# A change to a kernel

A Trainium2 kernel in Tile. Each change is traced through the code before it is run; then its result is given, and at the end why.

## The inputs

From the reference program:

~~~python
D_MODEL = 1024
BATCH = 1
SEQ = 256
DEPTH = 2
LRU_WIDTH = D_MODEL // 2
LRU_BLOCKS = 8
LRU_BLOCK = LRU_WIDTH // LRU_BLOCKS
CONV_WIDTH = 4
LRU_C = 8.0
RET_HEADS = 8
RET_DIM = 64
RET_WIDTH = RET_HEADS * RET_DIM
RET_CHUNK = 128
RET_THETA = 10000.0
AB_IN = 2 * LRU_WIDTH + 4 * RET_WIDTH
AB_OUT = LRU_WIDTH + RET_WIDTH
NSA_HEADS = 16
NSA_KV_GROUPS = 4
NSA_HEAD_DIM = 64
NSA_REP = NSA_HEADS // NSA_KV_GROUPS
KV_WIDTH = NSA_KV_GROUPS * NSA_HEAD_DIM
CMP_LEN = 32
CMP_STRIDE = 16
SLC_LEN = 64
SLC_TOPK = 16
WINDOW = 512
NSA_QBLOCK = 32
ROPE_THETA = 500000.0
ROT_DIM = NSA_HEAD_DIM // 4
NSA_IN = NSA_HEADS * NSA_HEAD_DIM + 6 * KV_WIDTH + 3 * NSA_HEADS
FFN_HIDDEN = ((8 * D_MODEL // 3 + 255) // 256) * 256
EPS = 1e-6
NEG = -1e30
BIG = 1e30
N_EVEN = (DEPTH + 1) // 2
N_ODD = DEPTH // 2
GRID_W = 64
CTX_LEN = 256
HEAD_DIM = 64
BRANCH_W = 256
N_BRANCH = 4
A_Q_HEADS = 4
A_KV_HEADS = 2
D_Q_HEADS = 4
D_KV_HEADS = 2
FNET_GROUPS = 4
SGU_GROUPS = 4
GROUP_W = 64
def setup_inputs(seed=0):
    out = dict(first_inputs(seed))
    for name, value in second_inputs(seed + 1).items():
        if name != "x":
            out[name + "_2"] = value
    return out
def setup_inputs(seed=0):
    import zlib
    import numpy as np
    out = dict(_drawn_inputs(seed))
    spreads = {}
    factors = {'attn_norm': 4.966,
     'conv_b': 2.922,
     'gate_a_b': 8.0,
     'gate_x_b': 8.0,
     'cmp_pe_k': 8.0,
     'cmp_pe_v': 32.118,
     'ffn_norm': 5.9,
     'final_norm': 5.69,
     'ctx_2': 4.615,
     'norm_w_2': 8.0,
     'b_ada_2': 3.622,
     'qn_a_2': 8.0,
     'kn_a_2': 8.0,
     'qn_d_2': 8.0,
     'kn_d_2': 8.0,
     'sink_d_2': 8.0,
     'b_sp_2': 8.0,
     'b_merge_2': 8.0}
    for name, (base, spread) in spreads.items():
        noise = np.random.default_rng([zlib.crc32(name.encode()), seed]).standard_normal(out[name].shape)
        drawn = base * np.exp(spread * noise) if base else spread * noise
        out[name] = jnp.asarray(drawn.astype(out[name].dtype))
    for name, factor in factors.items():
        out[name] = (out[name] * factor).astype(out[name].dtype)
    return out
~~~

## The kernel

This version passes the check below. Parts that the changes do not touch are left out, as marked.

~~~python
from contextlib import ExitStack, contextmanager, nullcontext
from itertools import chain
import numpy as np
import concourse.bass as bass
import concourse.tile as tile
from concourse import mybir
from concourse._compat import with_exitstack
FT = mybir.dt.float32
FR = mybir.dt.float32r
AF = mybir.ActivationFunctionType
OP = mybir.AluOpType
AX = mybir.AxisListType
PSUM = bass.MemoryType.PSUM
D = 1024
S = 256
# ... lines 16 to 27 left out
def _tables():
# ... lines 29 to 59 left out
    cc, sc = _cs(ac)
# ... lines 61 to 115 left out
def weight_plan(w):
# ... lines 117 to 139 left out
    def layer2(l, order, ahead):
        wi = w["w_in_2"][l]
        mg = _f(w["w_merge_2"][l])
        br = w["w_br_2"][l].copy()
        for r in (0, 1):
            br[r] = br[r][_hcols(HEADS2)]
        br = br.reshape(8, 128, 8, 128).transpose(2, 1, 0, 3)
# ... lines 147 to 217 left out
def _pack(d, axis):
    at, o = {}, 0
    for k, v in d.items():
        at[k] = (o, v.shape[axis])
# ... lines 222 to 230 left out
class Weights:
    def __init__(self, los, tc, big, raw, pair, src, plan, ahead=0):
        self.los, self.tc, self.nc, self.big, self.raw, self.pair, self.src, self.plan = los, tc, tc.nc, big, raw, pair, src, plan
        self.ahead, self.ready, self.slots, self.k, self.stash = ahead, [], [], 0, {}
        self.off = 0
        self.at = 0
    def keep(self, name, tags):
        at = [k for k in range(self.at, len(self.plan)) if self.plan[k][0] == name]
        self.stash.update(zip(at, tags))
    def load(self, name):
        n, w = self.plan[self.at]
        assert n == name, (n, name, self.at)
        t = self.raw.tile([128, 1024], FT, name="raw", tag="raw")
        self.nc.sync.dma_start(t[:, :w], self.src[self.off:self.off + 128 * w].rearrange("(p n) -> p n", p=128))
        self.off += 128 * w
        self.at += 1
        return t[:, :w]
    def piece(self, name, last=False):
        while len(self.ready) <= (0 if last else self.ahead) and self.at < len(self.plan):
            self.ready.append((self.plan[self.at][0], self.parts()))
        n, p = self.ready.pop(0)
        assert n == name, (n, name, self.at)
        return p
    def parts(self):
        src = self.load(self.plan[self.at][0])
        w = src.shape[1]
        self.k += 1
        tag = self.slots[self.k % len(self.slots)] if self.slots else self.stash.pop(self.at - 1, None)
# ... lines 259 to 262 left out
            hi = self.pair.tile([128, 1024], FR, name="whi", tag="whi")[:, :w]
            lo = self.pair.tile([128, 1024], FR, name="wlo", tag="wlo")[:, :w]
        self.nc.scalar.activation(hi, src, AF.Copy)
        self.los.append(self.nc.vector.tensor_sub(lo, src, hi).ins)
        return hi, lo
@with_exitstack
def kernel_body(ctx: ExitStack, tc: tile.TileContext, x_in, ctx_in, wmain, wctx, wada, params, rows, tabs, out,
# ... lines 270 to 272 left out
    cst = ctx.enter_context(tc.tile_pool(name="cst", bufs=1))
    raw = ctx.enter_context(tc.tile_pool(name="raw", bufs=nraw))
    pair = ctx.enter_context(tc.tile_pool(name="pair", bufs=npair))
    big = ctx.enter_context(tc.tile_pool(name="big", bufs=1))
    sml = ctx.enter_context(tc.tile_pool(name="sml", bufs=4))
    ps = ctx.enter_context(tc.tile_pool(name="ps", bufs=1, space=PSUM))
    los = []
    w_x, w_c, w_a = (Weights(los, tc, big, raw, pair, a, p, n) for a, p, n in zip((wmain, wctx, wada), plan, (1, 0, 0)))
    act, dve, pe, pool = nc.scalar, nc.vector, nc.tensor, nc.gpsimd
    def psum(tag):
        return ps.tile([128, 512], FT, name=tag, tag=tag, bufs={"P": 4, "Q": 2, "R": 2}[tag])
    def buf(tag, shape, dt=FT, bufs=1):
        return big.tile([128] + list(shape), dt, name=tag, tag=tag, bufs=bufs)
    def two(tag, shape, dt=FR):
        t = buf(tag, [2] + list(shape), dt)
        return t[:, 0], t[:, 1]
    class Env:
        def __init__(self, w, ring, bufs, acc, tr, sc, out):
            self.w, self.ring, self.bufs, self.acc, self.tr, self.sc, self.out = w, ring, bufs, acc, tr, sc, out
        def tmp(self, n, dt=FT):
            return big.tile([128, 520], dt, name=self.ring, tag=self.ring, bufs=self.bufs)[:, :n]
        def small(self, n, tag="s"):
            return sml.tile([128, 8], FT, name=tag, tag=self.ring, bufs=4 * self.bufs)[:, :n]
    X = Env(w_x, "ring", nring, "P", "Q", "R", "P")
    C = Env(w_c, "ringc", nringc, "R", "R", "R", "R")
# ... lines 298 to 302 left out
        return [t[:, place[k][0] - o0:place[k][0] - o0 + place[k][1]] for k in keys]
    def row(key, tag):
        o, n = ra[key]
        t = big.tile([128, n], FT, name=tag, tag=tag)
        nc.sync.dma_start(t, rows[o:o + n].partition_broadcast(128))
        return t
    def row_part(env, key, o, n):
        t = env.tmp(n)
        o += ra[key][0]
        nc.sync.dma_start(t, rows[o:o + n].partition_broadcast(128))
        return t
    marks = [None, None, None]
    def split(src, hi, lo):
        marks[:2] = act.activation(hi, src, AF.Copy), dve.tensor_sub(lo, src, hi)
    @contextmanager
    def after_marks():
        with tc.issue_after(marks[0].ins), tc.issue_after(marks[1].ins):
            yield
    def mm3(o, l, r, first, last):
# ... lines 322 to 333 stand in the diff
        for _ in range(n):
            next(g, None)
    def run(g):
        while True:
            try:
                next(g)
            except StopIteration as e:
                return e.value
    def beside(g, *others):
        while True:
            try:
                next(g)
            except StopIteration as e:
                return e.value
            for o in others:
                next(o, None)
            yield
    def add(o, gate=None):
# ... lines 352 to 354 left out
    def rsqrt(env, ss, n, scale):
        v, r = env.small(n, "v"), env.small(n, "r")
        dve.tensor_scalar(v, ss, scale, EPS, OP.mult, OP.add)
        pool.tensor_tensor(r, v, mhalf[:, :n], OP.pow)
        return r
    def rms_factor(env, src, junk, after=None):
        ss, v, r = (env.small(2, k) for k in ("ss", "v", "r"))
        for c in range(2):
            act.activation(junk[:, c * 512:c * 512 + 512], src[:, c * 512:c * 512 + 512], AF.Square,
                           accum_out=ss[:, c:c + 1])
        with tc.issue_after(after.ins) if after else nullcontext():
            dve.tensor_scalar(v[:, 0:1], ss[:, 0:1], 1.0 / D, EPS, OP.mult, OP.add)
        dve.scalar_tensor_tensor(v[:, 1:2], ss[:, 1:2], 1.0 / D, v[:, 0:1], OP.mult, OP.add)
        marks[2] = pool.tensor_tensor(r[:, 0:1], v[:, 1:2], mhalf[:, 0:1], OP.pow)
        return r[:, 0:1]
    def rms_scale(dst, src, r, gain):
        if gain is None:
            return dve.tensor_scalar(dst, src, r, None, OP.mult)
        return dve.scalar_tensor_tensor(dst, src, r, gain, OP.mult, OP.mult)
    def norm_f(env, src, gain, mod, xtag, tags, pre=None, tr=None):
        p = buf(tags[0], [8, S], FR), buf(tags[1], [8, S], FR)
        xb = buf(xtag, [2, D])
        last = None
        for t in range(2):
# ... lines 379 to 382 left out
            for b in range(2):
                c = slice(512 * b, 512 * b + 512)
                last = rms_scale(xb[:, t, c], srcs[b], r, None if gain is None else gain[:, c])
                pt = psum(tr or env.tr)
                for j in range(4):
                    pe.transpose(pt[:, rows128(j)], xb[:, t, rows128(4 * b + j)], ident)
                hi, lo = sub(p, A, slice(4 * b, 4 * b + 4), rows128(t))
                v = blk128(pt)
                if mod is None:
                    split(v, hi, lo)
                else:
                    h = blk128(env.tmp(512))
                    f, sh = (z if z is None else z[:, 4 * b:4 * b + 4] for z in mod)
                    if sh is None:
                        dve.tensor_tensor(h, v, f.unsqueeze(2).to_broadcast([128, 4, 128]), OP.mult)
                    elif b == 0:
                        for j in range(4):
                            act.activation(h[:, j], v[:, j], AF.Identity, bias=sh[:, j:j + 1], scale=f[:, j:j + 1])
                    else:
                        dve.tensor_tensor(h, v, f.unsqueeze(2).to_broadcast([128, 4, 128]), OP.mult)
                        dve.tensor_tensor(h, h, sh.unsqueeze(2).to_broadcast([128, 4, 128]), OP.add)
                    split(h, hi, lo)
# ... lines 405 to 408 left out
    def f_out(env, o, xf, name):
        f_mm(o, xf, env.w.piece(name))
    def f_mm(o, xf, wp):
        for k in range(8):
            mm3(o, sub(wp, A, rows128(k)), sub(xf, A, k), k == 0, k == 7)
    def f_two(env, xf, name, acc=None):
        o = psum(acc or env.acc)
        for j in range(2):
            f_out(env, o[:, j * S:(j + 1) * S], xf, name)
            yield
        return o
    def t_out(env, xf, name, n, step=2, own=None):
        o = [psum(env.acc), psum(env.acc)]
        wps = []
        def part(s, t):
            for j in range(step):
                k = s * step + j
                mm3(o[t][:, :n], sub(xf, A, k, rows128(t)), sub(wps[s], A, slice(j * n, j * n + n)), k == 0, k == 7)
        if own is not None:
            env.w.keep(name, ([None] * 3 + [own])[len(env.w.ready):])
        for s in range(8 // step):
            wps.append(env.w.piece(name))
            part(s, 0)
            if own is None:
                part(s, 1)
            yield
        if own is not None:
            for s in range(8 // step):
                part(s, 1)
        return o
    class Out:
        def __init__(self, env, nk, name, tags, own=(), ring=2):
# ... lines 441 to 489 left out
    def ffn(l, xtag, hook, pre):
        g = row(f"ffn_norm{l}", "F0")
        xf = yield from norm_f(X, x, g, None, xtag, ("B0", "B1"), pre)
# ... lines 493 to 514 left out
    def recur_params(ga_b, gx_b, lam):
# ... lines 516 to 518 left out
        act.activation(e, e, AF.Exp)
        dve.tensor_scalar(s_, e, 2.0, None, OP.add)
        dve.reciprocal(s_, s_)
# ... lines 522 to 535 left out
    def hybrid(hook):
        xf = yield from norm_f(X, x, None, (pvec[10], None), "M0", ("B0", "B1"))
        oq = yield from t_out(X, xf, "q", 512, own="M3")
        conv_w, conv_b = pvec[:2]
        with after_marks():
            sp2, sn4, hb_a, hb_x = recur_params(*pvec[2:5])
            dve.tensor_scalar(hb_mg, pvec[9], 0.5, None, OP.mult)
            for nm, t in zip(("c", "cc"), pvec[5:7]):
# ... lines 544 to 546 left out
        def rotate(o, dst):
            r = buf("M1", [2, 512])
            for t in range(2):
                v = lambda z: z.rearrange("p (h b a c) -> p h b a c", b=1, a=2, c=32)
                rope(v(r[:, t]), v(o[t]), ret_c[:, t * 64:t * 64 + 64], ret_s[:, t * 64:t * 64 + 64], 8, 1, 32,
                     v(X.tmp(512)), v(X.tmp(512)))
                pt = psum("R")
                for j in range(4):
                    pe.transpose(pt[:, rows128(j)], r[:, t, rows128(j)], ident)
                act.activation(dst[:, :, rows128(t)], blk128(pt), AF.Copy)
                yield
        xp = buf("C2", [4, S + 3])
        pool.memset(xp[:, :, 0:3], 0.0)
        for m2 in range(2):
            o = yield from f_two(X, xf, "xr")
            act.activation(xp[:, 2 * m2:2 * m2 + 2, 3:], o.rearrange("p (m n) -> p m n", m=2), AF.Copy)
# ... lines 563 to 569 left out
        def recur():
            for m2 in range(2):
                za, zx = psum("Q"), psum("Q")
                for j in range(2):
                    m = 2 * m2 + j
                    mm(za[:, j * S:(j + 1) * S], gw[0][:, rows128(m)], xc[:, m])
                    mm(zx[:, j * S:(j + 1) * S], gw[1][:, rows128(m)], xc[:, m])
                for j in range(2):
                    m = 2 * m2 + j
                    act.activation(tp[:, m], za[:, j * S:(j + 1) * S], AF.Tanh, bias=hb_a[:, m:m + 1], scale=0.5)
                    act.activation(ti[:, m], zx[:, j * S:(j + 1) * S], AF.Tanh, bias=hb_x[:, m:m + 1], scale=0.5)
                    act.activation(rd[:, m], tp[:, m], AF.Exp, bias=sn4[:, m:m + 1], scale=sn4[:, m:m + 1])
                    act.activation(tp[:, m], tp[:, m], AF.Tanh, bias=sp2[:, m:m + 1], scale=sp2[:, m:m + 1])
# ... lines 583 to 587 left out
                dve.scalar_tensor_tensor(b, b, 1.0, xc[:, m], OP.add, OP.mult)
                dve.tensor_scalar(a, a, -1.0, 1.0, OP.mult, OP.add)
                yield
            act.activation(rd, rd, AF.Sqrt, scale=-1.0)
            for m in range(4):
                dve.scalar_tensor_tensor(ti[:, m], ti[:, m], 0.5, rd[:, m], OP.mult, OP.mult)
                dve.tensor_tensor_scan(xc[:, m], tp[:, m], ti[:, m], 0.0, OP.mult, OP.add)
                yield
        rec = recur()
        qT, kT = two("M0", [4, S], FT)
        o = yield from beside(t_out(X, xf, "k", 512), rotate(oq, qT), rec)
        decay, = group(("decay",), tabs, ta, "C3")
        hook()
        rk = rotate(o, kT)
        vv, sg = two("M2", [2, 512], FT)
        o = yield from beside(t_out(X, xf, "v", 512), rk, rec)
        for t in range(2):
            act.activation(vv[:, t], o[t], AF.Copy)
        run(rk)
# ... lines 607 to 627 stand in the diff
        def group_norm(rp):
            for t in range(2):
                mu = X.small(8, "mu")
                dve.tensor_reduce(mu, heads(ro[t]), AX.X, OP.add)
                dve.tensor_scalar(mu, mu, -1.0 / 64, None, OP.mult)
                oc, sq = X.tmp(512), X.tmp(512)
                dve.tensor_tensor(heads(oc), heads(ro[t]), mu.unsqueeze(2).to_broadcast([128, 8, 64]), OP.add)
                act.activation(sq, oc, AF.Square)
                ss = X.small(8, "ss")
                dve.tensor_reduce(ss, heads(sq), AX.X, OP.add)
                r = rsqrt(X, ss, 8, 1.0 / 64)
                seen = len(los)
                yield
                with behind(seen):
                    dve.tensor_tensor(heads(oc), heads(oc), r.unsqueeze(2).to_broadcast([128, 8, 64]), OP.mult)
                dve.tensor_mul(oc, oc, sg[:, t])
                pt = psum("R")
                for j in range(4):
                    pe.transpose(pt[:, rows128(j)], oc[:, rows128(j)], ident)
# ... lines 647 to 653 stand in the diff
            m2 = slice(2 * c, 2 * c + 2)
            o = yield from beside(f_two(X, xf, "y"), gn)
            act.activation(gy[:, m2], o.rearrange("p (m n) -> p m n", m=2), AF.Gelu_apprx_tanh)
            dve.tensor_mul(gy[:, m2], gy[:, m2], xc[:, m2])
            split(gy[:, m2], *sub(lp, A, m2))
        run(gn)
        hook()
        o = Out(X, 8, "abo", "PPPP", ("M1", "M2"))
        for k in range(4):
            o.step(sub(lp, A, k))
            yield
        for k in range(4):
            o.step(sub(rp, A, k))
            yield
        return o
    def nsa(hook, pre):
        g = row("attn_norm1", "F0")
        xf = yield from norm_f(X, x, g, None, "M0", ("B0", "B1"), pre)
        hook(-1)
        nsa_c, nsa_s, kc_c, kc_s, nsa_m, cmp_m, cmp_v = group(
            ("nsa_c", "nsa_s", "kc_c", "kc_s", "nsa_m", "cmp_m", "cmp_v"), tabs, ta, "T2")
        w1, w2, pe_ = (dict(zip("kv", group((n + "_k", n + "_v"), params, pa, tag)))
                       for n, tag in (("w1", "M4"), ("w2", "n_w2"), ("pe", "n_pe")))
        def rope16(v, t, h):
            w = heads(v)[:, :, 0:16].rearrange("p h (b a c) -> p h b a c", b=1, a=2)
            s4 = lambda z: z.rearrange("p (h b a c) -> p h b a c", b=1, a=2, c=8)
            z = X.tmp(256)
            rope(w, w, nsa_c[:, t * 16:t * 16 + 16], nsa_s[:, t * 16:t * 16 + 16], h, 1, 8,
                 s4(z[:, :h * 16]), s4(z[:, 128:128 + h * 16]))
        kTb = buf("M1", [2, 2, 512], FR)
        kT = kTb[:, 0], kTb[:, 1]
        o = yield from t_out(X, xf, "kslcwin", 512, own="M3")
        for t in range(2):
            kk = X.tmp(512)
            act.activation(kk, o[t], AF.Copy)
            rope16(kk, t, 8)
            pt = psum("Q")
            for j in range(4):
                pe.transpose(pt[:, rows128(j)], kk[:, rows128(j)], ident)
            v = pt.rearrange("p (b g n) -> p b g n", b=2, g=2)
            split(v[:, 0], *sub(kT, A, A, slice(128 - 128 * t, 256 - 128 * t)))
            split(v[:, 1], *sub(kT, A, A, slice(256 + 128 * t, 384 + 128 * t)))
        hook()
        o = yield from t_out(X, xf, "kvcmp", 512)
        cc = buf("M0", [2, 8, 2, 64])
        for t in range(2):
            act.activation(cc[:, t, :, 0], heads(o[t]), AF.Copy)
            dve.tensor_copy(cc[:, t, :, 1], heads(o[t]))
        kcb, vcb = buf("n_kc", [2, 2, 32], FR), buf("vc1", [2, 2, 128])
# ... lines 703 to 705 left out
        act.activation(kcb.rearrange("p a g n -> p (a g n)"), nsa_m[:, 0:128], AF.Copy)
        def compress(n):
            blk = buf("fp", [16, 64], FT, 2)
            for g2 in range(2):
                pt = psum("R")
                for j in range(2):
                    for t in range(2):
                        c0 = (0 if n == "k" else 4) + 2 * g2 + j
                        pe.transpose(pt[:, j * S + t * 128:j * S + t * 128 + 128],
                                     cc[:, t, c0].rearrange("p b d -> p (b d)"), ident)
                for j in range(2):
                    gi = 2 * g2 + j
                    for b in range(2):
                        r0 = slice(64 * b, 64 * b + 64)
                        w = pt[r0, j * S:(j + 1) * S].rearrange("p (n k b) -> p b k n", k=8, b=2)
                        dst = blk[r0, :, gi * 15:gi * 15 + 15]
                        pb = pe_[n][r0, :].unsqueeze(2)
                        dve.tensor_tensor(dst[:, 0:8], w[:, b, :, 0:15], pb[:, 0:8].to_broadcast([64, 8, 15]), OP.add)
                        dve.tensor_tensor(dst[:, 8:16], w[:, b, :, 1:16], pb[:, 8:16].to_broadcast([64, 8, 15]),
                                          OP.add)
                yield
            ph = psum("R")
            for k in range(16):
                mm(ph[:64, :60], w1[n][:, k * 64:(k + 1) * 64], blk[:, k, :60], k == 0, k == 15)
            hT = buf("n_hT", [4, 32])
# ... lines 731 to 734 left out
            po = psum("R")
            if n == "v":
                for gp in range(2):
                    for b in range(2):
                        mm(po[64 * b:64 * b + 64, gp * 64:gp * 64 + 64], hf[:64, gp * 64:gp * 64 + 64], w2[n][:64, :])
                for b in range(4):
                    r0 = slice(32 * b, 32 * b + 32)
                    dve.tensor_copy(vcb[r0, b // 2, :, 64 * (b % 2):64 * (b % 2) + 64],
                                    po[r0, :128].rearrange("p (g n) -> p g n", g=2))
                yield
                return
            mm(po[:, :64], hf[:64, :], w2[n][:64, :])
            z = X.tmp(256)
            kc = z[:, 0:64]
            act.activation(kc, po[:, :64], AF.Copy)
            w = kc[:, 0:16].rearrange("p (h b a c) -> p h b a c", h=1, b=1, a=2)
            s4 = lambda z: z.rearrange("p (h b a c) -> p h b a c", b=1, a=2, c=8)
            rope(w, w, kc_c, kc_s, 1, 1, 8, s4(z[:, 128:144]), s4(z[:, 144:160]))
            dve.tensor_copy(z[:, 64:128], kc)
            pt = psum("R")
            pe.transpose(pt[:, :128], z[:, :128], ident)
            for half in range(2):
                r0 = slice(64 * half, 64 * half + 64)
                v = pt[r0, :128].rearrange("p (a b n) -> p a b n", a=2, b=2)[:, :, half, 0:16]
                split(v, *sub(kc2, r0, A, slice(16 * half, 16 * half + 16)))
            yield
        cmp_ = chain(compress("k"), compress("v"))
        qT = buf("M2", [8, S], FR), buf("M3", [8, S], FR)
        gates = buf("n_gt", [2, 48])
        p0 = 0
        for nm, n, h in (("q0", 384, 6), ("q1", 384, 6), ("q2g", 304, 4)):
            o = yield from t_out(X, xf, nm, n)
            for _ in range(3):
                next(cmp_, None)
            for t in range(2):
                qq = X.tmp(384)
                act.activation(qq[:, :h * 64], o[t][:, :h * 64], AF.Copy, scale=0.125)
                if nm == "q2g":
                    act.activation(gates[:, t], o[t][:, 256:304], AF.Tanh, scale=0.5)
                    dve.tensor_scalar(gates[:, t], gates[:, t], 0.5, 0.5, OP.mult, OP.add)
                rope16(qq[:, :h * 64], t, h)
                pt = psum("Q")
                for j in range(h // 2):
                    pe.transpose(pt[:, rows128(j)], qq[:, rows128(j)], ident)
                split(blk128(pt[:, :h * 64]), *sub(qT, A, slice(p0, p0 + h // 2), rows128(t)))
# ... lines 780 to 782 left out
        pcs = buf("F0", [4, S])
        def compressed():
            o = psum("R")
            for t in range(2):
                for p in range(8):
                    mm3(o[:, t * S + 32 * p:t * S + 32 * p + 32], sub(qT, A, p, rows128(t)), sub(kc2, A, p // 4), True, True)
            z, mr = X.tmp(512), X.tmp(64)
            hn = lambda v: v.rearrange("p (h n) -> p h n", n=16)
            mc, rc = mr[:, :32], mr[:, 32:]
            for t in range(2):
                dve.tensor_tensor(hn(z[:, t * S:(t + 1) * S]), hn(o[:, t * S:(t + 1) * S]),
                                  cmp_m[:, t * 16:t * 16 + 16].unsqueeze(1).to_broadcast([128, 16, 16]), OP.add)
            yield
            dve.tensor_reduce(mc, hn(z), AX.X, OP.max)
            dve.tensor_tensor(hn(z), hn(z), mc.unsqueeze(2).to_broadcast([128, 32, 16]), OP.subtract)
            act.activation(z, z, AF.Exp)
            yield
            dve.tensor_reduce(rc, hn(z), AX.X, OP.add)
            dve.reciprocal(rc, rc)
            dve.tensor_tensor(halves(rc), halves(rc), gates[:, :, 32:48], OP.mult)
            pc = buf("fp", [32, 32], FT, 2)
            pool.memset(pc, 0.0)
            for t in range(2):
                ts = slice(t * S, (t + 1) * S)
                dve.tensor_tensor(hn(z[:, ts]), hn(z[:, ts]),
                                  cmp_v[:, t * 16:t * 16 + 16].unsqueeze(1).to_broadcast([128, 16, 16]), OP.mult)
            dve.tensor_tensor(pc[:, :, 0:16], hn(z), rc.unsqueeze(2).to_broadcast([128, 32, 16]), OP.mult)
            yield
            for b in range(2):
                pt = psum("R")
                for k in range(2):
                    for t in range(2):
                        h0 = 16 * t + 4 * (2 * b + k)
                        pe.transpose(pt[:, k * S + t * 128:k * S + t * 128 + 128],
                                     pc[:, h0:h0 + 4].rearrange("p h n -> p (h n)"), ident)
                act.activation(pcs[:, 2 * b:2 * b + 2], halves(pt), AF.Copy)
                yield
        vv = buf("fp", [2, 512], FT, 2)
        cmp_ = compressed()
        o = yield from beside(t_out(X, xf, "vslcwin", 512), cmp_)
        for t in range(2):
            act.activation(vv[:, t], o[t], AF.Copy)
# ... lines 825 to 880 stand in the diff
            yield
        o = Out(X, 8, "nsao", "PPPP", ("M2", "M3"))
        for k in range(8):
            o.step(sub(oT, A, k))
            yield
        return o
    def modulation(parts, place=None, own=None):
        for l, j, names in parts:
            accs = own or two("M4", [D], FT)
            for k in range(8):
                t = w_a.load("ada")
                for nm, a in zip(names, accs):
                    if k == 0:
                        dve.tensor_scalar(a, t, mods[nm][:, 0:1], None, OP.mult)
                    else:
                        dve.scalar_tensor_tensor(a, t, mods[nm][:, k:k + 1], a, OP.mult, OP.add)
                yield
            for nm, a in zip(names, accs):
                if j < 2:
                    m = cst.tile([128, 8], FT, name=f"mod_{nm}{l}{j}")
                    for b in range(2):
                        o = psum("Q")
                        for k in range(4):
                            pe.transpose(o[:, rows128(k)], a[:, rows128(4 * b + k)], ident)
                        dve.tensor_reduce(m[:, 4 * b:4 * b + 4], blk128(o), AX.X, OP.add)
# ... lines 906 to 908 left out
                else:
                    m = place[nm] if own is None else a
                    for c in range(2):
                        o = psum("Q")
                        mm(o, ones, a[:, c * 512:c * 512 + 512])
# ... lines 914 to 918 left out
    def qk_norm(env, o, t, h, gain, dst, rot):
        n = h * 64
        sq = env.tmp(n)
        act.activation(sq, o, AF.Square)
        ss = env.small(h, "ss")
        dve.tensor_reduce(ss, heads(sq), AX.X, OP.add)
        r = rsqrt(env, ss, h, 1.0 / 64)
        seen = len(los)
        yield
        with behind(seen):
            d = env.tmp(n) if rot else dst
            dve.tensor_tensor(heads(d), heads(o), r.unsqueeze(2).to_broadcast([128, h, 64]), OP.mult)
        dve.tensor_mul(d, d, gain)
        if rot:
            v = lambda z: z.rearrange("p (h b a c) -> p h b a c", b=2, a=2, c=16)
            rope(v(dst), v(d), ax_c[:, t * 64:t * 64 + 64], ax_s[:, t * 64:t * 64 + 64], h, 2, 16,
                 v(sq), v(env.tmp(n)))
    def heads_in(env, o, l, br, rot, qT, kT, v):
        g = row_part(env, f"qk_{br}{l}", 0, 384)
        h = 6 if qT is not None else 2
        for t in range(2):
            d = env.tmp(h * 64)
            yield from qk_norm(env, o[t][0], t, h, g[:, (6 - h) * 64:], d, rot)
            act.activation(v[:, t], o[t][1], AF.Copy)
            if qT is not None:
                dve.tensor_scalar(d[:, :256], d[:, :256], 0.125, None, OP.mult)
            if env is X:
                yield
            pt = psum(env.tr)
            n = h // 2
            for j in range(n):
                pe.transpose(pt[:, rows128(j)], d[:, rows128(j)], ident)
            if qT is not None:
                split(blk128(pt[:, :256]), *sub(qT, A, A, rows128(t)))
            split(pt[:, rows128(n - 1)], *sub(kT, A, rows128(t)))
# ... lines 954 to 1029 stand in the diff
    def fourier(env, f, z, fw, yb):
        pf = psum(env.tr)
        for m in range(2):
            mm(pf[:, m * 256:m * 256 + 128], dch_c, fw[:, rows128(m)])
            mm(pf[:, m * 256 + 128:m * 256 + 256], dch_s, fw[:, rows128(m)])
        ab = env.tmp(512)
        dve.tensor_copy(ab, pf)
        yield
        fab = []
        for t in range(2):
            o = psum(env.tr)
            for m in range(2):
                mm(o[:, m * 256:(m + 1) * 256], f[:, m, rows128(t)], ab[:, m * 256:(m + 1) * 256])
            fab.append(halves(env.tmp(512)))
            act.activation(fab[t], halves(o), AF.Copy)
            yield
        o = psum(env.tr)
        for m in range(2):
            for t in range(2):
                mm(o[:, m * S:(m + 1) * S], fab[t][:, m, 0:128], dft_c[:, t * S:(t + 1) * S], t == 0, False)
                mm(o[:, m * S:(m + 1) * S], fab[t][:, m, 128:256], dft_s[:, t * S:(t + 1) * S], False, t == 1)
        if env is C:
            dve.tensor_mul(yb[:, 4:6], halves(o), z)
        else:
            y = halves(env.tmp(512))
            dve.tensor_mul(y, halves(o), z)
            split(y, *sub(yb, A, slice(4, 6)))
        yield
    def spatial(env, cv, cu, cz, spw, bsp, yb):
        o = psum(env.tr)
        for m in range(2):
            for gi in range(4):
                r0 = slice(64 * (gi % 2), 64 * (gi % 2) + 64)
                c0 = (gi // 2) * S + m * 128
                mm(o[r0, c0:c0 + 128], cv[:, m, gi * 64:gi * 64 + 64], spw[:, rows128(gi)])
        y = env.tmp(512)
        bb = halves(bsp).unsqueeze(2).to_broadcast([128, 2, 2, 128])
# ... lines 1067 to 1069 left out
        y = halves(y)
        if env is C:
            dve.tensor_mul(yb[:, 6:8], y, cu)
        else:
            dve.tensor_mul(y, y, cu)
            split(y, *sub(yb, A, slice(6, 8)))
        yield
    class Stream:
        def __init__(self, h, yb, acc, gates, put):
            self.h, self.yb, self.acc, self.gates, self.put, self.sg = h, yb, acc, gates, put, {}
    def merge_gate(streams, l, d):
        for s in streams:
            s.sg[d] = s.gates(d)
        for r2 in range(2):
            os = [psum(s.acc) for s in streams]
            for j in range(2):
                wp = X.w.piece("mg")
                for s, o in zip(streams, os):
# ... lines 1088 to 1090 left out
            for s, o in zip(streams, os):
                for j in range(2):
                    bc = l * 32 + (2 * r2 + j) * 8 + d
                    act.activation(s.sg[d][r2][:, j], o[:, j * S:(j + 1) * S], AF.Tanh, bias=hb_mg[:, bc:bc + 1], scale=0.5)
            yield
    def merge_branch(streams, d):
        wp = X.w.piece("br")
        for s in streams:
            sg = s.sg.pop(d)
            for r2 in range(2):
                o = psum("Q")
                for j in range(2):
                    for k in range(2):
                        kk = 2 * (2 * r2 + j) + k
                        mm3(o[:, j * S:(j + 1) * S], sub(wp, A, rows128(kk)), s.yb(kk), k == 0, k == 1)
                dve.scalar_tensor_tensor(sg[r2], sg[r2], 1.0, halves(o), OP.add, OP.mult)
# ... lines 1107 to 1113 left out
    def context():
        while ("cc", 0, 1) not in mods:
            yield
        xc = buf("C2", [2, D])
        nc.sync.dma_start(xc, ctx_in.rearrange("(t p) n -> p t n", p=128))
        h = yield from norm_f(C, xc, None, (mods["cc", 0, 1], mods["cc", 0, 0]), "C4", ("C0", "C1"))
        sink = row("sink0", "c_sink")
        yb = buf("C2", [8, S])
        kxb, vxb = buf("kc0", [2, 2, S], FR), buf("vc0", [2, 2, 128])
        scr = buf("C4", [4, 2, S])
        for i, br in enumerate("ad"):
            o = yield from t_out(C, h, "qkv" + br, 512)
            q = buf("cq", [2, 2, S], FR)
            qT, kT = (q[:, 0], q[:, 1]), (kxb[:, i, 0], kxb[:, i, 1])
# ... lines 1128 to 1157 left out
        for i, br in enumerate("ad"):
            kv[br, 1] = (kxb[:, i, 0], kxb[:, i, 1]), vxb[:, i]
            yield from heads_in(C, kv_of(o, i), 1, br, False, None, *kv[br, 1])
    def layer2(l, hook, pre, cx, side):
        h = yield from norm_f(X, x, None, (mods["c", l, 1], mods["c", l, 0]), "M0", ("B0", "B1"), pre, tr="Q" if l == 0 else "P")
        sink = row(f"sink{l}", "x_sink")
# ... lines 1164 to 1166 left out
        qs, ks, vs = {}, {}, {}
# ... lines 1168 to 1177 left out
        yb = buf("C3", [8, S], FR), buf("M4", [8, S], FR)
# ... lines 1179 to 1181 left out
        def attn():
            run(side)
            for br in "ad":
                kc, vc = kv[br, l]
# ... lines 1186 to 1214 left out
        if cx is not None:
            hc, yc = cx[0]
# ... lines 1217 to 1251 left out
    ident, mhalf = group(("ident", "mhalf"), tabs, ta, "ident", cst)
# ... lines 1253 to 1268 left out
        for _ in range(n):
# ... lines 1270 to 1275 left out
    w_c.slots = ["M1", "M2", "M3"]
    o = run(ffn(0, "C1", lambda j: (first(j, 0 if j < 0 else 2), side_by(0 if j < 8 else 2)), add(o)))
    run(m)
    w_c.slots = []
    o = run(nsa(lambda p=None: side_by(0 if p is None or p < 0 else 1), add(o)))
    late, gates = buf("M3", [2, D]), two("M2", [D], FT)
# ... lines 1282 to 1284 left out
    w_c.slots = ["M1", "M0", None]
# ... lines 1286 to 1289 left out
    def final(t, o=o):
        resid(o, t)
        ss, v, r = (X.small(4, k) for k in ("ss", "v", "r"))
# ... lines 1293 to 1305 left out
        last = pool.tensor_tensor(r[:, 1:2], v[:, 1:2], mhalf[:, 0:1], OP.pow)
# ... lines 1307 to 1315 left out
    w_c.slots = ["M1"]
# ... lines 1317 to 1319 left out
    w_c.slots = []
# ... lines 1321 to 1335 left out
def kernel(**inputs):
# ... lines 1337 to 1340 left out
    aps = [nc.dram_tensor(k, a.shape, mybir.dt.from_np(a.dtype), kind="ExternalInput").ap() for k, a in arrays.items()]
    aps.append(nc.dram_tensor("out_0_dram", (S, D), FT, kind="ExternalOutput").ap())
# ... lines 1343 to 1346 left out
~~~

## The check

Each version is built for the chip and then run in the instruction-level simulator with its race detector on. The run must end, and the outputs must be finite and agree with the reference within bounds. A version can fail by a data race, a semaphore race, a deadlock, NaN or inf, wrong values, a read of memory that it has not written, or a refusal by the build. The simulator fills memory that was never written with NaN and refuses most reads of bytes that still belong to an earlier tile. Tile gives a tile its slot at its first write; tiles of one tag take their slots in the order in which the code first writes them, while other ready work may be reordered; a deadlock over slots is found when the kernel is built.

## Change 1, to the kernel above

~~~diff
--- before.py
+++ after.py
@@ -322,12 +322,17 @@
         pe.matmul(o, l[1], r[0], start=first, stop=False)
         pe.matmul(o, l[0], r[1], start=False, stop=False)
         pe.matmul(o, l[0], r[0], start=False, stop=last)
+    def halves3(os, ls, rs):
+        for k, (a, b) in enumerate(((1, 0), (0, 1), (0, 0))):
+            for o, l, r in zip(os, ls, rs):
+                pe.matmul(o, l[a], r[b], start=k == 0, stop=k == 2)
     def mm(o, l, r, first=True, last=True):
         pe.matmul(o, l, r, start=first, stop=last)
     def sub(p, *idx):
         return p[0][idx], p[1][idx]
     A = slice(None)
     rows128 = lambda t: slice(t * 128, t * 128 + 128)
+    HALF = slice(0, 64), slice(64, 128)
     blk128 = lambda z: z.rearrange("p (k n) -> p k n", n=128)
     heads = lambda z: z.rearrange("p (h d) -> p h d", d=64)
     def bg(g, n=1):
@@ -607,21 +612,29 @@
         hook()
         ro = [psum("Q"), psum("Q")]
         def retention():
-            for h in range(8):
-                r0 = slice(64 * (h % 2), 64 * (h % 2) + 64)
-                s = psum("P")
-                mm(s[:, 0:256], kT[r0, h // 2, 0:128], qT[r0, h // 2, :])
-                mm(s[:, 256:384], kT[r0, h // 2, 128:256], qT[r0, h // 2, 128:256])
-                st = X.tmp(384)
-                dve.tensor_mul(st[:, :256], s[:, :256], decay[:, h * 256:(h + 1) * 256])
-                dve.tensor_mul(st[:, 256:], s[:, 256:384], decay[:, h * 256:h * 256 + 128])
-                hc = slice(64 * h, 64 * h + 64)
-                mm(ro[0][:, hc], st[:, 0:128], vv[:, 0, hc])
-                mm(ro[1][:, hc], st[:, 128:256], vv[:, 0, hc], True, False)
-                mm(ro[1][:, hc], st[:, 256:384], vv[:, 1, hc], False, True)
-                yield
+            def scores(i):
+                ss = psum("R"), psum("R")
+                for c, kc, qc in ((slice(0, 256), rows128(0), A), (slice(256, 384), rows128(1), rows128(1))):
+                    for r0, s in zip(HALF, ss):
+                        mm(s[:, c], kT[r0, i, kc], qT[r0, i, qc])
+                return ss
+            ss = scores(0)
+            for i in range(4):
+                sts = []
+                for h, s in zip((2 * i, 2 * i + 1), ss):
+                    st = X.tmp(384)
+                    dve.tensor_mul(st[:, :256], s[:, :256], decay[:, h * 256:(h + 1) * 256])
+                    dve.tensor_mul(st[:, 256:], s[:, 256:384], decay[:, h * 256:h * 256 + 128])
+                    sts.append((st, slice(64 * h, 64 * h + 64)))
+                yield
+                for st, hc in sts:
+                    mm(ro[0][:, hc], st[:, 0:128], vv[:, 0, hc])
+                    mm(ro[1][:, hc], st[:, 128:256], vv[:, 0, hc], True, False)
+                    mm(ro[1][:, hc], st[:, 256:384], vv[:, 1, hc], False, True)
+                if i < 3:
+                    ss = scores(i + 1)
         ret = retention()
-        o = yield from beside(t_out(X, xf, "g", 512), ret, ret, rec)
+        o = yield from beside(t_out(X, xf, "g", 512), ret, rec)
         run(rec)
         for t in range(2):
             act.activation(sg[:, t], o[t], AF.Silu)
@@ -647,7 +660,7 @@
                 split(blk128(pt), *sub(rp, A, A, rows128(t)))
                 yield
         rp = two("M0", [4, S])
-        gn = group_norm(rp)
+        gn = chain(ret, group_norm(rp))
         gy = buf("fp", [4, S], FT, 2)
         lp = two("M3", [4, S])
         for c in range(2):
@@ -825,56 +838,58 @@
         run(cmp_)
         w_c.slots = ["M0", "M4"]
         oT = buf("B0", [8, S], FR), buf("B1", [8, S], FR)
-        def scores(p, half):
-            r0 = slice(64 * half, 64 * half + 64)
+        def scores(p, t):
             s = psum("P"), psum("P")
-            mm3(s[0][:, :S], sub(qT, r0, p, rows128(0)), sub(kT, r0, p // 4, slice(128, 384)), True, True)
-            mm3(s[1], sub(qT, r0, p, rows128(1)), sub(kT, r0, p // 4), True, True)
+            c, w = ((slice(128, 384), S), (A, 512))[t]
+            halves3([z[:, :w] for z in s], [sub(qT, r0, p, rows128(t)) for r0 in HALF],
+                    [sub(kT, r0, p // 4, c) for r0 in HALF])
             return s
-        Es = buf("C3", [2, 768])
-        def softmax(p, half, s):
-            E = Es[:, half]
+        Es = buf("C3", [3, 512])
+        Es = halves(Es[:, 0]), Es[:, 1:3]
+        def softmax(p, t, s):
+            w = (128, 256)[t]
+            e4 = Es[t].rearrange("p h (b n) -> p (h b) n", b=2)
             mx, rs = X.small(4, "mx"), X.small(4, "rs")
-            parts = [(2 * t + i, s[t][:, i * w:i * w + w], E[:, c + i * w:c + i * w + w], m)
-                     for t, w, c, ms in ((0, 128, 0, (nsa_m[:, 128:256],) * 2), (1, 256, S, (nsa_m[:, 128:384], nsa_m[:, 0:256])))
-                     for i, m in enumerate(ms)]
-            for k, z, e, m in parts:
-                dve.tensor_tensor_reduce(e, z, m, 1.0, -3e38, OP.add, OP.max, mx[:, k:k + 1])
+            ms = ((nsa_m[:, 128:256],) * 2, (nsa_m[:, 128:384], nsa_m[:, 0:256]))[t]
+            for k in range(4):
+                dve.tensor_tensor_reduce(e4[:, k], s[k // 2][:, k % 2 * w:k % 2 * w + w], ms[k % 2], 1.0, -3e38, OP.add,
+                                         OP.max, mx[:, k:k + 1])
             dve.tensor_scalar(mx, mx, -1.0, None, OP.mult)
-            for k, z, e, m in parts:
-                act.activation(e, e, AF.Exp, bias=mx[:, k:k + 1], accum_out=rs[:, k:k + 1])
+            for k in range(4):
+                act.activation(e4[:, k], e4[:, k], AF.Exp, bias=mx[:, k:k + 1], accum_out=rs[:, k:k + 1])
             dve.reciprocal(rs, rs)
-            hp = 4 * p + 2 * half
-            dve.tensor_tensor(halves(rs), halves(rs), gates[:, :, hp:hp + 2], OP.mult)
-            for t, w, c in ((0, 128, 0), (1, 256, S)):
-                e = halves(E[:, c:c + 2 * w])
-                dve.tensor_tensor(e, e, rs[:, 2 * t:2 * t + 2].unsqueeze(2).to_broadcast([128, 2, w]), OP.mult)
-        units = [(p, half) for p in range(8) for half in range(2)]
+            dve.tensor_tensor(rs, rs, gates[:, t, 4 * p:4 * p + 4], OP.mult)
+            dve.tensor_tensor(e4, e4, rs.unsqueeze(2).to_broadcast([128, 4, w]), OP.mult)
+        units = [(p, t) for p in range(8) for t in range(2)]
         ss = {u: scores(*u) for u in units[:2]}
         softmax(*units[0], ss[units[0]])
-        for k, (p, half) in enumerate(units):
+        for k, (p, t) in enumerate(units):
             gp = p // 4
-            r0 = slice(64 * half, 64 * half + 64)
             if k < 15:
                 softmax(*units[k + 1], ss[units[k + 1]])
-            if half == 0:
-                po = ss[p, 1][0][:, S:]
+            if t == 0:
+                po = psum("P")[:, :S]
                 mm(po, vcb[:, p % 2, gp], pcs[:, p // 2], True, False)
-            ta_, tb_ = psum("Q"), psum("Q")
-            for o, c in ((ta_[:, 0:128], 0), (ta_[:, 256:384], 128), (tb_[:, 0:128], 256), (ta_[:, 128:256], 384),
-                         (ta_[:, 384:512], 512), (tb_[:, 128:256], 640)):
-                pe.transpose(o, Es[:, half, c:c + 128], ident)
-            yield
-            pa_s, pb_s = X.tmp(512), X.tmp(256)
-            act.activation(pa_s, ta_, AF.Copy)
-            dve.tensor_copy(pb_s, tb_[:, :256])
-            gcol = (2 * gp + half) * 64
-            for br in range(2):
-                c0 = br * 256 + gcol
-                mm(po[r0], vv[:, 0, c0:c0 + 64], pa_s[:, br * 256:br * 256 + 256], False, False)
-                mm(po[r0, 128:], vv[:, 1, c0:c0 + 64], pb_s[:, br * 128:br * 128 + 128], False, br == 1)
+            blocks = ([(0, 0), (1, 0)], [(0, 1), (0, 0), (1, 0), (1, 1)])[t]
+            nb = len(blocks)
+            pts = [psum("Q") for _ in range(t + 1)]
+            at = lambda zs, h, j: zs[(h * nb + j) // 4][:, rows128((h * nb + j) % 4)]
+            for h in range(2):
+                for j in range(nb):
+                    pe.transpose(at(pts, h, j), Es[t][:, h, rows128(j)], ident)
+            yield
+            pTs = [X.tmp(512) for _ in pts]
+            if t == 0:
+                dve.tensor_copy(pTs[0], pts[0])
+            else:
+                for z, pt in zip(pTs, pts):
+                    act.activation(z, pt, AF.Copy)
+            for j, (br, kt) in enumerate(blocks):
+                for h, r0 in enumerate(HALF):
+                    c0 = br * 256 + (2 * gp + h) * 64
+                    mm(po[r0, rows128(t)], vv[:, kt, c0:c0 + 64], at(pTs, h, j), False, t == 1 and j == nb - 1)
             hook(p)
-            if half == 1:
+            if t == 1:
                 split(po, *sub(oT, A, p))
             if k < 14:
                 ss[units[k + 2]] = scores(*units[k + 2])
@@ -954,76 +969,76 @@
             yield
     def attend(env, qT, kT, vs, mask, sink, z, yb, base):
         nk, nj = S * len(kT), 2 * len(kT)
-        one_bank = env is C
-        def probs(p, half):
-            r0 = slice(64 * half, 64 * half + 64)
-            s2 = psum(env.sc) if one_bank else None
+        one = env is C
+        def probs(p, t):
+            s = psum(env.sc), psum(env.sc)
+            for i, kp in enumerate(kT):
+                halves3([z[:, i * S:(i + 1) * S] for z in s], [sub(qT, r0, p, rows128(t)) for r0 in HALF],
+                        [sub(kp, r0) for r0 in HALF])
             Es = []
-            for t in range(2):
-                s = s2[:, t * S:(t + 1) * S] if one_bank else psum(env.sc)
-                for i, kp in enumerate(kT):
-                    mm3(s[:, i * S:(i + 1) * S], sub(qT, r0, p, rows128(t)), sub(kp, r0), True, True)
+            mx, rs = env.small(2, "mx"), env.small(2, "rs")
+            sk = None if sink is None else sink[:, 2 * p:2 * p + 2]
+            for h in range(2):
+                c = slice(h, h + 1)
                 E = env.tmp(513)
                 Es.append(E)
-                mx, rs = env.small(1, "mx"), env.small(1, "rs")
-                sk = None if sink is None else sink[:, 2 * p + half:2 * p + half + 1]
                 if mask is not None:
-                    dve.tensor_tensor_reduce(E[:, :nk], s[:, :nk], mask[t], 1.0, sk, OP.add, OP.max, mx)
-                    dve.tensor_copy(E[:, nk:nk + 1], sk)
-                    dve.tensor_scalar(mx, mx, -1.0, None, OP.mult)
-                    act.activation(E[:, :nk + 1], E[:, :nk + 1], AF.Exp, bias=mx, accum_out=rs)
+                    dve.tensor_tensor_reduce(E[:, :nk], s[h][:, :nk], mask[t], 1.0, sk[:, c], OP.add, OP.max, mx[:, c])
+                    dve.tensor_copy(E[:, nk:nk + 1], sk[:, c])
                 else:
-                    dve.tensor_reduce(mx, s[:, :nk], AX.X, OP.max)
+                    dve.tensor_reduce(mx[:, c], s[h][:, :nk], AX.X, OP.max)
+            if mask is None and sk is not None:
+                dve.tensor_tensor(mx, mx, sk, OP.max)
+            dve.tensor_scalar(mx, mx, -1.0, None, OP.mult)
+            for h, E in enumerate(Es):
+                c = slice(h, h + 1)
+                if mask is not None:
+                    act.activation(E[:, :nk + 1], E[:, :nk + 1], AF.Exp, bias=mx[:, c], accum_out=rs[:, c])
+                else:
+                    act.activation(E[:, :nk], s[h][:, :nk], AF.Exp, bias=mx[:, c], accum_out=rs[:, c])
                     if sk is not None:
-                        dve.tensor_tensor(mx, mx, sk, OP.max)
-                    dve.tensor_scalar(mx, mx, -1.0, None, OP.mult)
-                    act.activation(E[:, :nk], s[:, :nk], AF.Exp, bias=mx, accum_out=rs)
-                    if sk is not None:
-                        act.activation(E[:, nk:nk + 1], sk, AF.Exp, bias=mx)
-                        dve.tensor_add(rs, rs, E[:, nk:nk + 1])
-                dve.reciprocal(rs, rs)
-                dve.tensor_scalar(E[:, :nk], E[:, :nk], rs, None, OP.mult)
+                        act.activation(E[:, nk:nk + 1], sk[:, c], AF.Exp, bias=mx[:, c])
+                        dve.tensor_add(rs[:, c], rs[:, c], E[:, nk:nk + 1])
+            dve.reciprocal(rs, rs)
+            for h, E in enumerate(Es):
+                dve.tensor_scalar(E[:, :nk], E[:, :nk], rs[:, h:h + 1], None, OP.mult)
             return Es
-        def weigh(o, half, pT):
-            r0 = slice(64 * half, 64 * half + 64)
-            for j in range(nj):
-                mm(o[r0, :S], vs[j][:, r0], pT[j // 2][:, (j % 2) * S:(j % 2 + 1) * S], j == 0, j == nj - 1)
-        units = [(p, half) for p in range(2) for half in range(2)]
+        at = lambda zs, h, j: zs[(h * nj + j) // 4][:, rows128((h * nj + j) % 4)]
+        units = [(p, t) for p in range(2) for t in range(2)]
         Es = {units[0]: probs(*units[0])}
         yield
-        pTs = {}
-        for k, (p, half) in enumerate(units):
-            if not one_bank and k < 3:
+        for k, (p, t) in enumerate(units):
+            if not one and k < 3:
                 Es[units[k + 1]] = probs(*units[k + 1])
-            if not one_bank and half == 0:
+            if not one and t == 0:
                 o = psum(env.out)
             pts = [psum(env.tr) for _ in range(nj // 2)]
-            for t in range(2):
+            for h in range(2):
                 for j in range(nj):
-                    c0 = (j % 2) * S + t * 128
-                    pe.transpose(pts[j // 2][:, c0:c0 + 128], Es[p, half][t][:, rows128(j)], ident)
-            pTs[half] = [env.tmp(512) for _ in pts]
-            for i, pT in enumerate(pTs[half]):
+                    pe.transpose(at(pts, h, j), Es[p, t][h][:, rows128(j)], ident)
+            pTs = [env.tmp(512) for _ in pts]
+            for i, pT in enumerate(pTs):
                 if i == 0:
                     act.activation(pT, pts[i], AF.Copy)
                 else:
                     dve.tensor_copy(pT, pts[i])
-            if not one_bank:
-                weigh(o, half, pTs[half])
-            yield
-            if half == 1:
-                if one_bank:
-                    o = psum(env.out)
-                    for h in range(2):
-                        weigh(o, h, pTs[h])
-                    dve.tensor_mul(yb[:, base + p], o[:, :S], z[:, p])
-                else:
-                    yf = env.tmp(S)
-                    dve.tensor_mul(yf, o[:, :S], z[:, p])
-                    split(yf, *sub(yb, A, base + p))
-                yield
-            if one_bank and k < 3:
-                Es[units[k + 1]] = probs(*units[k + 1])
+            yield
+            if one:
+                o = psum(env.out)
+            for j in range(nj):
+                for h, r0 in enumerate(HALF):
+                    mm(o[r0, rows128(t)], vs[j][:, r0], at(pTs, h, j), j == 0, j == nj - 1)
+            if one:
+                dve.tensor_mul(yb[:, base + p, rows128(t)], o[:, rows128(t)], z[:, p, rows128(t)])
+                if t == 1:
+                    yield
+                if k < 3:
+                    Es[units[k + 1]] = probs(*units[k + 1])
+                    yield
+            elif t == 1:
+                yf = env.tmp(S)
+                dve.tensor_mul(yf, o[:, :S], z[:, p])
+                split(yf, *sub(yb, A, base + p))
                 yield
     def halves(z):
         return z.rearrange("p (m n) -> p m n", m=2)
~~~

### Trace

1. Hunks in order.
   - Helpers: `halves3` issues three passes over two outputs. `HALF` is the pair of partition halves 0-63 and 64-127.
   - Retention: head pairs instead of single heads. Scores move from one "P" tile to two "R" tiles, two `X.tmp(384)` live across a yield, and `ret` is stepped once per `t_out` yield.
   - `gn = chain(ret, group_norm(rp))`.
   - nsa: units become (p, t). `Es` (tag C3) becomes [3, 512], `po` gets its own "P" tile, and transposes use one or two "Q" tiles.
   - `attend`: units become (p, t). Two `env.sc` tiles per unit, `mx` and `rs` of two columns, `pTs` held across a yield, output written by 128 columns.

2. `halves3` arithmetic. `mm3` runs l[1]r[0], l[0]r[1], l[0]r[0]. The pairs ((1,0),(0,1),(0,0)) are the same three, with start on k == 0 and stop on k == 2. Does interleaving two open groups clear one another's bits? The outputs are two separate `psum` tiles, hence separate banks, and the Trainium skill's PSUM page limits a start's clearing to the output's own bank and quadrants. In `attend` with two key parts, the columns of i = 1 start after the i = 0 group in that bank is complete, so the cleared bits are no longer needed.

3. Row tiles. The operands of `HALF[0]` and `HALF[1]` lie in different row groups, which may run concurrently. The skill says two row tiles must not write one bank together. Each of `s[0]`, `s[1]` receives only one half, in retention (`zip(HALF, ss)`) as in `halves3`. Within one call no bank gets both.

4. Retention values. For i = 0, heads 0 and 1: columns 0:256 from keys 0:128 and all queries, columns 256:384 from keys 128:256 and queries 128:256, equal to the old `kT[r0, h // 2, ...]`. The decay index still uses h = 2i, 2i+1. At i = 3 these are heads 6 and 7, with `hc` 384:448 and 448:512. In `ro[1]` each head's True/False pair is followed at once by its False/True partner, so no open group is cleared.

5. Are all steps of `ret` run? `t_out` with step 2 yields four times. Call 1: scores(0), products of pair 0. Call 2: pair 0 into `ro`, scores(1), products 1. Call 4: pair 2 into `ro`, scores(3), products 3. Pair 3's matmuls remain. The chain's first `next` finishes them, then enters `group_norm`, whose first read of `ro[0]` follows. `beside(f_two..., gn)` makes that call in c = 0, and `run(gn)` drains the rest.

6. Buffers across that delay. `rp = two("M0")` shares the tag of `qT, kT`. The last score read was in call 4, before `rp`'s first write in `group_norm`. Pair 3 reads `vv` (M2) and two ring tiles. M2 is next requested by `Out(... ("M1", "M2"))` after `run(gn)`. `xc` and `sg` are untouched by it. Closed by program order plus tracked releases.

7. "Q" and "R" pressure here. `ro` holds both Q slots. `rec` needs Q only in its first two steps, done during the "k" product. "R" score tiles are written and read inside one call of `ret`, since the products follow `scores(i + 1)` before the next yield. `rk` was run to its end earlier.

8. nsa scores and masks. t = 0 takes kT columns 128:384 (slc t0, win t0), w = 128, both masks `nsa_m[:, 128:256]`. t = 1 takes all 512, w = 256, masks 128:384 and 0:256. Both match the old `parts`. k = 2h + branch, so `gates[:, t, 4p:4p+4]` gives column 4p + 2h + branch, the old `hp + i`.

9. `Es` shapes. [3, 512] is 1536 floats, 6144 bytes, as [2, 768] was. `halves(Es[:, 0])` is [128, 2, 256]; merging (h b) has strides 256 and 128, which fit. `Es[:, 1:3]` is [128, 2, 512], strides 512 and 256, which fit. Slots alternate with t, so softmax(k+1) writes the region that unit k is not about to transpose.

10. "P" now has a separate `po`: is the 4-slot tag exceeded? Units 0 and 1 fill four. `softmax` of unit 0 frees two, and at k = 0 `softmax` of unit 1 frees the other two before `po` is written. Then scores(2) gives three live. k = 1: softmax(2) frees two, `split(po)` frees one, scores(3) takes two. k = 2: softmax(3) frees those, and a new `po` follows. k = 14, 15 allocate no more scores. Peak is four, at the start.

11. nsa weighting. Blocks for t = 0: (0,0),(1,0). For t = 1: (0,1),(0,0),(1,0),(1,1), following the key order slc t1, slc t0, win t0, win t1. `at` with nb = 2 gives tile 0 quarters 0..3; with nb = 4, tile h quarter j. The first `mm(po, ...)` has start and covers all 128 partitions and 256 columns, setting the bits. All later ones have start False, so both column halves accumulate. Columns 0:128 never carry stop. The skill says `last_mm` behaves as 0, and the earlier code's final stop also fell on `po[r0, 128:]` only.

12. `attend` numerics. Sink columns `2p:2p+2` indexed by h equal `2p + half`. Negation comes after both maxima and before either Exp. In the unmasked path the Exp reads `s[h]`, `E[:, nk]` is written before its add, and column 512 lies inside the 520-wide tile. `rs[:, c]` is filled for both h before the reciprocal.

13. `attend` output. h = 0 and h = 1 groups are open together in one bank, on partitions 0-63 and 64-127. Starts clear per quadrant, so neither touches the other. The skill allows different column tiles in one bank. At t = 1 the start clears bits of columns 0:128, whose group is complete; data stays. For X, `o[:, :S]` is read only after t = 1. For C a fresh `o` is read only in `rows128(t)`, which was written.

14. Could two simultaneous `env.sc` tiles deadlock? R has two slots. For C: both score tiles are read by Exp inside `probs`, then one `pts`, then one `o`, each read before the next yield. For X, an unmasked unit needs both R slots at once. The driver and the C side of layer 2 are left out.

15. Ring use. X peaks at E(k), E(k+1) and two `pTs`: six, as before. Across the yield four are now live instead of two. C falls from four (older `pTs` plus two E plus one) to three. `nring` and the work interleaved there are not printed, so this stays a small open risk. Yield counts: X 1+4+2 = 7 both ways, C 1+4+2+3 = 10 both ways, so the pacing of side work holds.

16. Weighing. No printed line yields a fault. The riskiest new access is the interleaved two-half accumulation in `attend`, closed by `o[r0, rows128(t)]` keeping the halves in separate quadrants. Next is the extra `po` tile, closed by `softmax(*units[k + 1], ...)` standing before it. The residual doubt is slot pressure in "R" and the ring where code is omitted. The forecast is a pass.

Verdict before the run: it passes the check (chance of passing: 84 in 100).

### Result

The version passed the check. It also gave the right result on a Trainium2 chip.

## Why change 1 passed

A near version deadlocked:

~~~text
DeadlockException: Deadlock detected!
Tile n_hT_4264 (needed by I-4265, InstMemset from kernel.py::744) is waiting for a slot of tag 'n_hT' (without tag= or offset=, a tile's tag is its name) of pool 'big' (bufs=1); all of that tag's slots are held by n_hT_4002.
Tile x_sink_12059 (needed by I-12060, InstDMACopy from kernel.py::307) is waiting for a slot of tag 'x_sink' (without tag= or offset=, a tile's tag is its name) of pool 'big' (bufs=1); all of that tag's slots are held by x_sink_8110.
[cut]
~~~

From that version to this one:

~~~diff
--- before.py
+++ after.py
@@ -1031,5 +1031,6 @@
             if one:
                 dve.tensor_mul(yb[:, base + p, rows128(t)], o[:, rows128(t)], z[:, p, rows128(t)])
-                yield
+                if t == 1:
+                    yield
                 if k < 3:
                     Es[units[k + 1]] = probs(*units[k + 1])
~~~

The weakest place is the pacing of the interleaved generators. A context pass of `attend` is advanced a few yields at a time beside layer work, so its yield count decides where its tiles stand in first-write order.

The old context pass had 1 + 4 + 2 + 3 = 10 yields. The new one has 1 at the start, 4 after `pTs`, 2 under `if t == 1:`, and 3 under `if k < 3:`, again 10. The X pass keeps 7.

The near version yielded after every `dve.tensor_mul(yb[:, base + p, rows128(t)], ...)`, which makes 12. Each context `attend` then took two more steps, and later context work was traced later against the layer work. Tile gives the slots of a tag in code order, so later tracing can close a cycle. The message shows `n_hT_4264` waiting for `n_hT_4002`, and `x_sink_12059` for `x_sink_8110`, both in bufs=1 tags. The rest is cut, so the edge that closes the cycle is likely a context tile or weight piece, not named.

The rule of first-write order comes from the stated check; the link to the yield from the message and the one differing line. `if t == 1:` restores the count.

The trace in hindsight. Step 15 decided it: "X 1+4+2 = 7 both ways, C 1+4+2+3 = 10 both ways" recounts correctly, and this is exactly what the near version broke, with 12 for C. Step 16 then ranked the interleaved accumulation and the extra `po` as riskiest and left the yield count out; the near run puts the danger in pacing. Steps 7, 14 and 15 rest partly on left-out lines: the body of `recur`, the driver and `nring`. The result settles the open doubt about slots of "R" and of the ring for this build. The chip run gave the right result, which supports the bank and quadrant reasoning of steps 3 and 13.

To carry over. When a generator that is stepped beside other work is restructured over slot-limited tags, count its yields per call before and after for each environment, since two extra yields alone preceded a slot deadlock here.
